# A change to a kernel

A Trainium2 kernel in raw Bass. Each change is traced through the code before it is run; then its result is given, and at the end why.

## The inputs

From the reference program:

~~~python
D_MODEL = 2048
BATCH = 1
SEQ = 256
DEPTH = 1
HEAD_DIM = 128
N_SB_HEADS = 8
N_NSA_HEADS = 8
N_NSA_KV = 2
NSA_GROUP = N_NSA_HEADS // N_NSA_KV
SB_WIDTH = N_SB_HEADS * HEAD_DIM
NSA_WIDTH = N_NSA_HEADS * HEAD_DIM
KV_WIDTH = N_NSA_KV * HEAD_DIM
MIX_WIDTH = SB_WIDTH + NSA_WIDTH
N_GATES = 3 * N_NSA_HEADS
IN_SPLITS = (SB_WIDTH, SB_WIDTH, SB_WIDTH, NSA_WIDTH, KV_WIDTH, KV_WIDTH, KV_WIDTH, KV_WIDTH, KV_WIDTH, KV_WIDTH, N_GATES)
IN_COLS = sum(IN_SPLITS)
Q_BLOCK = 128
CMP_BLOCK = 32
CMP_STRIDE = 16
CMP_HIDDEN = 256
SEL_BLOCK = 64
N_SELECT = 16
SEL_Q_CHUNK = 32
WINDOW = 512
N_BUCKETS = 32
MAX_DISTANCE = 128
PEER_HEADS = 8
PEER_N_KEYS = 128
PEER_N_EXPERTS = PEER_N_KEYS * PEER_N_KEYS
PEER_D_KEY = 256
PEER_TOPK = 16
PEER_TOKEN_CHUNK = 128
EPS = 1e-6
NEG = -1e30
BIG = 1e30
kernel_name = 'hybrid_sb_nsa_peer_layer'
_drawn_inputs = setup_inputs
def setup_inputs(seed: int = 0) -> dict:
    key = jax.random.key(seed)
    ks = jax.random.split(key, 19)
    f32 = jnp.float32
    L = DEPTH
    def nrm(k, shape, scale):
        return jax.random.normal(k, shape, f32) * scale
    def gain(k, shape):
        return 1.0 + 0.02 * jax.random.normal(k, shape, f32)
    return {
        'x': nrm(ks[0], (BATCH, SEQ, D_MODEL), 1.0),
        'norm1_g': gain(ks[1], (L, D_MODEL)),
        'w_in': nrm(ks[2], (L, D_MODEL, IN_COLS), D_MODEL ** -0.5),
        'cmp_pe': nrm(ks[3], (L, CMP_BLOCK, HEAD_DIM), 0.2),
        'cmp_k_w1': nrm(ks[4], (L, CMP_BLOCK * HEAD_DIM, CMP_HIDDEN), (CMP_BLOCK * HEAD_DIM) ** -0.5),
        'cmp_k_w2': nrm(ks[5], (L, CMP_HIDDEN, HEAD_DIM), CMP_HIDDEN ** -0.5),
        'cmp_v_w1': nrm(ks[6], (L, CMP_BLOCK * HEAD_DIM, CMP_HIDDEN), (CMP_BLOCK * HEAD_DIM) ** -0.5),
        'cmp_v_w2': nrm(ks[7], (L, CMP_HIDDEN, HEAD_DIM), CMP_HIDDEN ** -0.5),
        'q_norm_g': gain(ks[8], (L, HEAD_DIM)),
        'k_norm_g': gain(ks[9], (L, HEAD_DIM)),
        'rel_bias_table': nrm(ks[10], (N_BUCKETS, N_NSA_HEADS), 0.5),
        'sb_out_g': gain(ks[11], (L, SB_WIDTH)),
        'nsa_out_g': gain(ks[12], (L, NSA_WIDTH)),
        'w_out': nrm(ks[13], (L, MIX_WIDTH, D_MODEL), MIX_WIDTH ** -0.5),
        'norm2_g': gain(ks[14], (L, D_MODEL)),
        'peer_w_query': nrm(ks[15], (L, D_MODEL, PEER_HEADS * PEER_D_KEY), D_MODEL ** -0.5),
        'peer_sub_keys': nrm(ks[16], (L, PEER_HEADS, 2, PEER_N_KEYS, PEER_D_KEY // 2), (PEER_D_KEY // 2) ** -0.5),
        'peer_expert_u': nrm(ks[17], (L, PEER_N_EXPERTS, D_MODEL), D_MODEL ** -0.5),
        'peer_expert_v': nrm(ks[18], (L, PEER_N_EXPERTS, D_MODEL), 0.5),
    }
def setup_inputs(seed=0):
    import zlib
    import numpy as np
    out = dict(_drawn_inputs(seed))
    spreads = {}
    factors = {'q_norm_g': 3.388,
     'k_norm_g': 3.317,
     'sb_out_g': 28.928,
     'nsa_out_g': 29.453,
     'norm2_g': 16.037}
    for name, (base, spread) in spreads.items():
        noise = np.random.default_rng([zlib.crc32(name.encode()), seed]).standard_normal(out[name].shape)
        drawn = base * np.exp(spread * noise) if base else spread * noise
        out[name] = jnp.asarray(drawn.astype(out[name].dtype))
    for name, factor in factors.items():
        out[name] = (out[name] * factor).astype(out[name].dtype)
    return out
~~~

## The kernel

This version passes the check below. Parts that the changes do not touch are left out, as marked.

~~~python
from contextlib import ExitStack
import numpy as np
import concourse.bass as bass
from concourse import mybir
ALU = mybir.AluOpType
ACT = mybir.ActivationFunctionType
F32 = mybir.dt.float32
F32R = mybir.dt.float32r
U32 = mybir.dt.uint32
AX_X = mybir.AxisListType.X
P = 128
T = 256
D = 2048
TT = T // P
KC = D // P
HD = 128
NH = 8
NG = 2
GROUP = NH // NG
IN_COLS = 5656
EPS = 1e-6
NEG = -1e30
SCALE = HD ** -0.5
CMP_BLOCK, CMP_STRIDE, CMP_HIDDEN = 32, 16, 256
NC = (T - CMP_BLOCK) // CMP_STRIDE + 1
# ... lines 26 to 30 left out
COL_QSB, COL_KSB, COL_VSB, COL_Q = 0, 1024, 2048, 3072
COL_KCMP, COL_VCMP, COL_KSLC, COL_VSLC, COL_KWIN, COL_VWIN, COL_GATE = 4096, 4352, 4608, 4864, 5120, 5376, 5632
N_GATES = IN_COLS - COL_GATE
G_NORM1, G_NORM2, G_MIX, G_Q, G_K, G_PE = 0, 16, 32, 48, 49, 50
G_ALL = G_PE + CMP_BLOCK
RAW = 4
SPLIT = 2
STEP = 1024
CHUNK = 512
W_IN_CHUNKS = COL_GATE // CHUNK
STEPS_PER_CHUNK = D * CHUNK // P // STEP
TAIL_STEPS = 2
TAIL_K = KC // TAIL_STEPS
W_CHUNKS = D // CHUNK
CMP_STEPS = 2 * CMP_BLOCK * HD * CMP_HIDDEN // P // STEP
# ... lines 46 to 52 left out
RAW_CMP = RAW_IN + W_IN_CHUNKS * STEPS_PER_CHUNK
RAW_OUT = RAW_CMP + CMP_STEPS
RAW_QUERY = RAW_OUT + W_CHUNKS * STEPS_PER_CHUNK
RAW_U = RAW_QUERY + W_CHUNKS * STEPS_PER_CHUNK
RAW_V = RAW_U + E_STEPS
SP_IN = 0
SP_TAIL = SP_IN + W_IN_CHUNKS * STEPS_PER_CHUNK
SP_OUT = SP_TAIL + TAIL_STEPS
SP_QUERY = SP_OUT + W_CHUNKS * STEPS_PER_CHUNK
SP_U = SP_QUERY + W_CHUNKS * STEPS_PER_CHUNK
SP_V = SP_U + U_UNITS
CH_IN, CH_TAIL, CH_OUT = 0, W_IN_CHUNKS, W_IN_CHUNKS + 1
CH_QUERY = CH_OUT + W_CHUNKS
BIAS_W = 512
BESIDE = 3
BESIDE_STEPS = BESIDE * STEPS_PER_CHUNK
FIRST_BESIDE = W_IN_CHUNKS - BESIDE
ROUNDS = 2 * NH // 2
NE_T = NE // P
# ... lines 72 to 85 left out
def layer(nc, x, norm1_g, w_in, cmp_pe, cmp_k_w1, cmp_k_w2, cmp_v_w1, cmp_v_w2, q_norm_g, k_norm_g,
          rel_bias_table, sb_out_g, nsa_out_g, w_out, norm2_g, peer_w_query, peer_sub_keys,
          peer_expert_u, peer_expert_v, onehot, out):
    with ExitStack() as ctx:
# ... lines 90 to 92 left out
        def sem(name):
            if name not in sems:
                sems[name] = ctx.enter_context(nc.semaphore(name))
            return sems[name]
        x1_dram = nc.dram_tensor("x1_dram", [T, D], F32, kind="Internal").ap()
        bias_dram = nc.dram_tensor("bias_dram", [NH, P, BIAS_W + 1], F32, kind="Internal").ap()
        big = sb("big", [P, NE_T * T])
        raw = sb("raw", [P, RAW, STEP])
        split_hi = sb("split_hi", [P, SPLIT, STEP], F32R)
        split_lo = sb("split_lo", [P, SPLIT, STEP], F32R)
        ht = sb("ht", [P, KC, 2 * T], F32R)
        ident = sb("ident", [P, P])
# ... lines 105 to 112 left out
        ps = ctx.enter_context(nc.psum_tensor("ps", [P, 8, 512], F32))
        psf = ps[:, :, :].rearrange("p b n -> p (b n)")
# ... lines 115 to 119 left out
        ssq = tiny(8)
        x1_ssq = tiny(TT * W_CHUNKS)
        rstd = tiny(8)
        gates = tiny(TT * N_GATES)
        nssq = tiny(24)
        nrstd = tiny(24)
# ... lines 126 to 134 left out
        krstd = tiny(2)
# ... lines 136 to 142 left out
        X = part(TT * D).rearrange("p (t d) -> p t d", t=TT)
        A_PROJ = TT * D
        PROJ = part(TT * IN_COLS).rearrange("p (t n) -> p t n", t=TT)
        MIX = part(TT * D).rearrange("p (t d) -> p t d", t=TT)
        A_XN = A_PROJ + TT * IN_COLS + TT * D
        XN = part(TT * D).rearrange("p (t d) -> p t d", t=TT)
# ... lines 149 to 156 left out
        A_QT = at_big[0]
        QT = part(NH * T).rearrange("p (h n) -> p h n", h=NH)
        KT = part(2 * NG * T).rearrange("p (b g n) -> p b g n", b=2, g=NG)
        KVC = part(2 * NG * T).rearrange("p (b g n) -> p b g n", b=2, g=NG)
        W2S = part(512).rearrange("p (w n) -> p w n", w=4)
        neg_tri, neg_ones, before = part(P), part(P), part(P)
        cmp_p = KVC.rearrange("p b g n -> p (b g n)")[:, 0:16 * NC]
        SQ = big[:, A_QT:A_QT + 2048]
        SQK = big[:, A_QT + 2048:A_QT + 3072]
        gain_rows = MIX[:, 0, 1536:1536 + P]
        HG = big[:, A_XN:A_XN + 512].rearrange("p (v n) -> p v n", v=2)
        HGT = big[:, A_XN + 512:A_XN + 768].rearrange("p (w n) -> p w n", w=4)
# ... lines 169 to 174 stand in the diff
        tail_raw = MIX[:, 1, BIAS_W:BIAS_W + KC * N_GATES]
        ROWB = MIX[0:NH, 0, 0:BIAS_W]
        TABLE = MIX[0:N_BUCKETS, 0, 1024:1024 + NH]
        ONEHOT = MIX[0:N_BUCKETS, 1, 0:BIAS_W]
        Q = big[:, A_PROJ:A_PROJ + TT * D].rearrange("p (t d) -> p t d", t=TT)
# ... lines 180 to 183 left out
        S = part(4096).rearrange("p (t w n) -> p t w n", t=TT, w=HP)
# ... lines 185 to 210 left out
        raw_loaded = [sem(f"raw_loaded{i}") for i in range(RAW)]
        hi_done, split_done, split_free = sem("hi_done"), sem("split_done"), sem("split_free")
        acc_free = sem("acc_free")
# ... lines 214 to 219 stand in the diff
        @block.sync
        def _(sp):
            def load(slot, src, shape=None):
# ... lines 223 to 225 left out
                sp.dma_start(dst, src).then_inc(raw_loaded[slot], 16)
# ... lines 227 to 231 left out
            for t in range(TT):
                sp.dma_start(X[:, t, :], x_rows[:, t, :]).then_inc(sem(f"x_loaded{t}"), 16)
            for src, row, n in ((norm1_g[0], G_NORM1, 16), (norm2_g[0], G_NORM2, 16), (sb_out_g[0], G_MIX, 8),
                                (nsa_out_g[0], G_MIX + 8, 8), (q_norm_g[0], G_Q, 1), (k_norm_g[0], G_K, 1)):
                sp.dma_start(gain_rows[row:row + n, :], src.rearrange("(a n) -> a n", n=P)).then_inc(sem("gains_loaded"), 16)
# ... lines 237 to 239 left out
            sp.dma_start(W_TAIL, win_k[:, :, COL_GATE:IN_COLS]).then_inc(sem("tail_loaded"), 16)
# ... lines 241 to 245 left out
            for s in range(CMP_STEPS):
                if s < RAW:
                    sp.wait_ge(split_done, SP_TAIL - RAW + s + 1)
# ... lines 249 to 253 left out
            for s in range(RAW):
                sp.wait_ge(cmp_used, CMP_STEPS - RAW + s + 1)
                load(s, wout_k[:, 2 * s:2 * s + 2, 0:CHUNK], (2, CHUNK))
            for s in range(RAW, STEPS_PER_CHUNK):
                sp.wait_ge(split_done, SP_OUT + s - RAW + 1)
# ... lines 259 to 283 left out
            with sp.Fori(1, NE_T // 2) as pair:
                i = pair * 2
                for s in range(RAW):
                    sp.wait_ge(split_done, i * 2 + s - RAW + SP_V + 1)
# ... lines 288 to 296 left out
        def _(pool):
            made = sem("constants")
            pool.memset(ident[:], 0.0).then_inc(made, 1)
# ... lines 300 to 314 left out
            def power(n, v):
                pool.wait_ge(sem("mean_square"), n)
                pool.tensor_tensor(v, v, minus_half[0:v.shape[0], 0:v.shape[1]], ALU.pow).then_inc(sem("inverse_rms"), 1)
            power(1, rstd[:, 0:TT])
            pool.wait_ge(sem("rows_turned"), 1)
            pool.memset(MIX[:, :, 1024:2048], 0.0).then_inc(sem("nsa_cleared"), 1)
            pool.wait_ge(sem("bias_rows"), 1)
# ... lines 322 to 334 stand in the diff
        def _(act):
            act_step = sem("act_step")
            steps = [0]
            def link(ins):
                steps[0] += 1
                ins.then_inc(act_step, 1)
                act.wait_ge(act_step, steps[0])
            def loaded_at(slot, uses):
                act.wait_ge(raw_loaded[slot], 16 * uses)
            def hi_steps(uses0, n0, a, b):
                for s in range(a, b):
                    loaded_at(s % RAW, uses0 + (s // RAW + 1))
                    act.wait_ge(split_free, n0 + s + 1)
                    act.activation(split_hi[:, s % SPLIT, :], raw[:, s % RAW, :], ACT.Copy).then_inc(hi_done, 1)
# ... lines 349 to 375 stand in the diff
            act.preload_act_table_set("natural_log_exp_and_others")
            for n in range(BESIDE_STEPS):
                g = FIRST_BESIDE * STEPS_PER_CHUNK + n
                if n >= SPLIT:
                    loaded(act, g % RAW, RAW_IN + g)
                    act.wait_ge(split_free, SP_IN + g + 1)
                    act.activation(split_hi[:, g % SPLIT, :], raw[:, g % RAW, :], ACT.Copy).then_inc(hi_done, 1)
                b = n // 12
                if n % 12 == 1:
                    act.wait_ge(sem("sb_turned"), b + 1)
                    act.activation(QKT[:, :, 0:T], ps[:, 4:8, 0:T], ACT.Copy, scale=SCALE).then_inc(sem("sb_q"), 1)
                if n % 12 == 4:
                    act.wait_ge(sem("sb_z"), b + 1)
                    link(act.activation(T1, ps[:, 4:8, 0:384], ACT.Abs))
                    act.activation(T1f, T1f, ACT.Exp, scale=-1.0).then_inc(sem("sb_exp_abs"), 1)
# ... lines 391 to 393 left out
                if n % 12 == 9:
                    act.wait_ge(sem("sb_cumsum"), b + 1)
                    act.activation(T1, ps[:, 4:8, 0:384], ACT.Exp).then_inc(sem("sb_exp"), 1)
            act.wait_ge(sem("tail_loaded"), 16)
# ... lines 398 to 411 stand in the diff
            act.activation(HGT.rearrange("p w n -> p (w n)"), ps[:, 4, 0:256], ACT.Copy).then_inc(sem("hidden_t"), 1)
            def round_exp(r):
# ... lines 414 to 420 left out
            def round_turned(r):
# ... lines 422 to 424 left out
                act.activation(T2r[:, r % 2].rearrange("p b n -> p (b n)"), psf[:, 4 * 512:4 * 512 + 6 * P], ACT.Copy).then_inc(sem("ns_pt"), 1)
            for r in range(ROUNDS + 1):
                if r < ROUNDS:
                    round_exp(r)
                if r == 1:
                    act.wait_ge(sem("cmp_shifted"), 1)
# ... lines 431 to 450 stand in the diff
                for n in range(STEPS_PER_CHUNK):
                    hi_steps(c * 2 + RAW_QUERY // RAW, c * STEPS_PER_CHUNK + SP_QUERY, n, n + 1)
                    if n == 1 and c == 1:
                        act.wait_ge(sem("keys_turned"), 1)
                        act.activation(SKT.rearrange("p w n -> p (w n)"), psf[:, 4 * 512:8 * 512], ACT.Copy).then_inc(sem("keys_ready"), 1)
# ... lines 456 to 458 left out
            def unit_part(i, j, u):
                n = i * UNITS + j * UNITS + u
                act.wait_ge(u_turned, n + 1)
                act.wait_ge(split_free, n + SP_U - 1)
                act.activation(unit_hi[:, u * UNIT:(u + 1) * UNIT], ps[:, u, :], ACT.Copy).then_inc(hi_done, 1)
# ... lines 464 to 486 left out
            act.activation(PICK[:, 2], PICK[:, 2], ACT.Exp).then_inc(sem("best_exp"), 1)
# ... lines 488 to 515 left out
            def v_tile(i, j):
                act.wait_ge(split_free, i * 2 + 2 * j + SP_V)
                if j == 0:
                    act.wait_ge(sem("gates_built"), BUILD_STEPS + 2)
                act.activation(w_hi[:, j, :], WACT[:, bass.ds(i + j, 1), :].rearrange("p a c -> p (a c)"), ACT.Copy).then_inc(sem("w_hi_done"), 1)
                for f in range(2):
                    slot = 2 * j + f
                    act.wait_ge(raw_loaded[slot], i * 8 + 16 * (RAW_V // RAW + 1))
                    act.wait_ge(split_free, i * 2 + 2 * j + f + SP_V + 1)
                    act.activation(split_hi[:, f, :], raw[:, slot, :], ACT.Copy).then_inc(hi_done, 1)
# ... lines 526 to 530 left out
        def _(dve):
            dve_step = sem("dve_step")
            steps = [0]
            def link(ins):
                steps[0] += 1
                ins.then_inc(dve_step, 1)
                dve.wait_ge(dve_step, steps[0])
            def flag(name, n=1):
                dve.sem_inc(sem(name), n)
            def lo(slot, n, width=STEP):
                dve.wait_ge(hi_done, n + 1)
                dve.tensor_tensor(split_lo[:, slot % SPLIT, 0:width], raw[:, slot, 0:width],
                                  split_hi[:, slot % SPLIT, 0:width].bitcast(F32), ALU.subtract).then_inc(split_done, 1)
            norms = [0]
            def inverse_rms(dst, sums, n):
                norms[0] += 1
                dve.tensor_scalar(dst, sums, 1.0 / n, EPS, ALU.mult, ALU.add).then_inc(sem("mean_square"), 1)
                dve.wait_ge(sem("inverse_rms"), norms[0])
            def squares(src, dst, dump=None):
# ... lines 550 to 565 stand in the diff
            def bank_pair(parity, width):
                return ps[:, 2 * parity:2 * parity + 2, 0:width]
            def to_proj(c, parity, n_end):
                dve.wait_ge(split_free, n_end + 2)
                dve.tensor_copy(PROJ[:, :, bass.ds(c * CHUNK, CHUNK)], bank_pair(parity, CHUNK)).then_inc(acc_free, 1)
            dve.wait_ge(sem("x_loaded0"), 16)
# ... lines 572 to 578 stand in the diff
            dve.memset(ROWB[:, T + 1:BIAS_W], NEG).then_inc(sem("bias_rows"), 1)
            turned_lo(0, G_NORM1)
            for s in range(SPLIT):
                lo(s, SP_IN + s)
# ... lines 583 to 587 left out
            q_rows = PROJ[:, :, COL_Q:COL_Q + NH * HD]
            gate = gates.rearrange("p (t h r) -> p t h r", t=TT, r=3)
            def q_squares(t):
                return dve.tensor_tensor(SQ[:, t * 1024:(t + 1) * 1024], q_rows[:, t, :], q_rows[:, t, :], ALU.mult)
            def k_squares():
                for b, col in enumerate((COL_KSLC, COL_KWIN)):
# ... lines 594 to 608 stand in the diff
                        o = 16 + b * 4 + t * NG
                        ins = dve.tensor_tensor(v, v, nrstd[:, o:o + NG].unsqueeze(2).broadcast_to([P, NG, HD]), ALU.mult)
                ins.then_inc(sem("nsa_normed"), 1)
            def blocks():
                pe = gain_cols[:, G_PE:G_ALL].unsqueeze(2).broadcast_to([P, CMP_BLOCK, NC])
                dve.wait_ge(sem("blocks_cleared"), 2)
                for v in range(2):
                    for g in range(NG):
                        src = KVC[:, v, g, :]
                        windows = bass.AP(tensor=src.tensor, offset=src.offset, ap=[list(src.ap[0]), [1, CMP_BLOCK], [CMP_STRIDE, NC]])
                        dve.tensor_tensor(BLK[:, v, :, 32 * g:32 * g + NC], windows, pe, ALU.add).then_inc(sem("blocks_ready"), 1)
# ... lines 620 to 626 left out
            def sb_softplus(b):
                dve.wait_ge(sem("sb_ln"), b + 1)
                link(dve.scalar_tensor_tensor(out=T2, in0=ps[:, 4:8, 0:384], scalar=0.0, in1=T1, op0=ALU.max, op1=ALU.add))
                for v in diagonal(T2):
                    dve.tensor_tensor(v, v, mask4, ALU.mult).then_inc(sem("sb_softplus"), 1)
            def sb_weights(b):
                dve.wait_ge(sem("sb_exp"), b + 1)
                for v in diagonal(T1):
                    dve.scalar_tensor_tensor(out=v, in0=v, scalar=1.0, in1=mask4, op0=ALU.min, op1=ALU.mult).then_inc(sem("sb_a"), 1)
            def sb_out(b):
                dve.wait_ge(sem("sb_pv"), b + 1)
                dve.tensor_copy(MIX[:, :, b * 512:(b + 1) * 512].rearrange("p t (h d) -> p h t d", h=4),
                                ps[:, 4:6, :].rearrange("p b (h t d) -> p (b h) t d", h=2, t=TT)).then_inc(sem("sb_out"), 1)
# ... lines 640 to 646 left out
            for n in range(BESIDE_STEPS):
# ... lines 648 to 656 left out
                    sb_softplus(b)
                if n % 12 == 9:
                    sb_weights(b)
# ... lines 660 to 667 stand in the diff
                dve.wait_ge(hi_done, SP_TAIL + s + 1)
                w = TAIL_K * N_GATES
                dve.tensor_tensor(split_lo[:, s, 0:w], tail_raw[:, s * w:(s + 1) * w],
                                  split_hi[:, s, 0:w].bitcast(F32), ALU.subtract).then_inc(split_done, 1)
            dve.wait_ge(sem("kvc_ready"), 1)
            blocks()
# ... lines 674 to 689 stand in the diff
                    dve.wait_ge(sem("ns_p_turned"), r - 1)
                for h in range(2):
                    for t in range(TT):
# ... lines 693 to 698 left out
                dve.tensor_scalar(round_neg[:, r % 2], round_max[:, r % 2], -1.0, None, ALU.mult).then_inc(sem("ns_shifted"), 1)
# ... lines 700 to 721 left out
            dve.tensor_tensor(KCV[0:NC, 0], KCV[0:NC, 0], krstd[0:NC].unsqueeze(2).broadcast_to([NC, NG, HD]), ALU.mult).then_inc(sem("kc_ready"), 1)
            round_scores(1)
            dve.wait_ge(sem("kc_turned"), 1)
            dve.tensor_scalar(KCT.rearrange("p g n -> p (g n)"), ps[:, 4, 256:288], gain_cols[:, G_K:G_K + 1], SCALE, ALU.mult, ALU.mult).then_inc(sem("kct_ready"), 1)
# ... lines 726 to 736 left out
            dve.tensor_tensor(cpr, cpr, row_max.unsqueeze(2).broadcast_to([P, 16, NC]), ALU.subtract).then_inc(sem("cmp_shifted"), 1)
            for r in range(2, ROUNDS + 2):
# ... lines 739 to 741 left out
                if r == 3:
                    dve.wait_ge(sem("cmp_exp"), 1)
                    link(dve.tensor_reduce(row_sum, cpr, AX_X, ALU.add))
                    link(dve.reciprocal(row_sum, row_sum))
                    rs = row_sum.rearrange("p (h t) -> p h t", t=TT)
# ... lines 747 to 755 stand in the diff
                ins = dve.scalar_tensor_tensor(out=v, in0=psf[:, 2048 + n * P:2048 + (n + 1) * P],
# ... lines 757 to 769 stand in the diff
                dve.tensor_tensor(v, v, bank_pair((CH_OUT + c) % 2, CHUNK), ALU.add).then_inc(sem("x1_ready"), 1)
                dve.wait_ge(sem("x1_ready"), c + 1)
                dve.sem_inc(acc_free, 1)
                for t in range(TT):
                    ins = squares(v[:, t, :], x1_ssq[:, t * W_CHUNKS + c:t * W_CHUNKS + c + 1],
                                  XN[:, 0, t * CHUNK:(t + 1) * CHUNK])
# ... lines 776 to 782 stand in the diff
            for s in range(SPLIT):
                lo(s, SP_QUERY + s)
# ... lines 785 to 791 stand in the diff
                dve.tensor_copy(Q[:, :, c * CHUNK:(c + 1) * CHUNK], bank_pair((CH_QUERY + c) % 2, CHUNK)).then_inc(acc_free, 1)
            def scores_out(c):
                dve.wait_ge(sem("scores"), c + 1)
# ... lines 795 to 805 left out
            dve.wait_ge(sem("scores_read"), W_CHUNKS)
            def unit_part(i, j, u):
                dve.wait_ge(hi_done, i * UNITS + j * UNITS + u + SP_U + 1)
                dve.tensor_tensor(unit_lo[:, u * UNIT:(u + 1) * UNIT], ps[:, u, :],
                                  unit_hi[:, u * UNIT:(u + 1) * UNIT].bitcast(F32), ALU.subtract).then_inc(split_done, 1)
            def s_sum_of(i, j):
                dve.wait_ge(split_free, i * UNITS + (j + 1) * UNITS + SP_U + 2)
# ... lines 813 to 815 left out
                dve.tensor_tensor(s_sum[:, j % 2, :], s_sum[:, j % 2, :], ps[:, 4 + j % 2, T:2 * T], ALU.add).then_inc(sem("s_summed"), 1)
# ... lines 817 to 961 left out
            with dve.Fori(0, NE_T // 2) as pair:
                i = pair * 2
                for j in range(2):
# ... lines 965 to 967 left out
                    for f in range(2):
                        dve.wait_ge(hi_done, i * 2 + 2 * j + f + SP_V + 1)
                        dve.tensor_tensor(split_lo[:, f, :], raw[:, 2 * j + f, :],
                                          split_hi[:, f, :].bitcast(F32), ALU.subtract).then_inc(split_done, 1)
            dve.wait_ge(sem("x1_loaded"), 16)
            dve.wait_ge(split_free, SP_V + E_STEPS + 2)
            for t in range(TT):
# ... lines 975 to 985 stand in the diff
                pe.wait_ge(split_done, n + 1)
                for j, k in enumerate(ks):
                    w_h = split_hi[:, slot, j * width:(j + 1) * width]
                    w_l = split_lo[:, slot, j * width:(j + 1) * width]
                    for t in range(TT):
                        h_h = ht[:, k, t * P:(t + 1) * P]
                        h_l = ht[:, k, T + t * P:T + (t + 1) * P]
                        pe.matmul(acc[t], h_h, w_h, start=k == 0, stop=False)
                        pe.matmul(acc[t], h_h, w_l, start=False, stop=False)
                        ins = pe.matmul(acc[t], h_l, w_h, start=False, stop=k == KC - 1)
                ins.then_inc(split_free, 1)
            def rows_turned_lo(use, s):
                pe.wait_ge(sem("ht_lo"), KC * use + max(2 * s + 2, 4))
            def gemm_chunk(ch, parity, n0, use):
                pe.wait_ge(acc_free, ch + 1)
                acc = [ps[:, 2 * parity + t, :] for t in range(TT)]
                for s in range(STEPS_PER_CHUNK):
                    if parity == (CH_IN, CH_OUT, CH_QUERY)[use] % 2:
                        rows_turned_lo(use, s)
                    gemm_step(acc, s % SPLIT, (2 * s, 2 * s + 1), CHUNK, n0 + s, s == STEPS_PER_CHUNK - 1)
# ... lines 1006 to 1028 left out
            def sb_values(b):
                pe.wait_ge(sem("sb_a"), 2 * b + 2)
                for h in range(4):
                    c = COL_VSB + (4 * b + h) * HD
                    o = ps[:, 4 + h // 2, (h % 2) * T:(h % 2 + 1) * T]
                    pe.matmul(o[:, 0:P], T1[:, h, 0:P], PROJ[:, 0, c:c + HD], start=True, stop=True)
# ... lines 1035 to 1043 stand in the diff
                        l = CMP_L * s + j
                        ins = pe.matmul(ps[0:64, v, 0:CMP_HIDDEN], BLK[:, v, l, :], raw[:, g % RAW, j * CMP_HIDDEN:(j + 1) * CMP_HIDDEN],
                                        start=l == 0, stop=l == CMP_BLOCK - 1)
                    ins.then_inc(cmp_used, 1)
# ... lines 1048 to 1051 left out
            pe.sem_inc(split_free, 2)
            pe.wait_ge(sem("constants"), 11)
            pe.wait_ge(sem("gains_loaded"), 16 * 7)
            pe.transpose(psf[:, 0:G_ALL], gain_rows[0:G_ALL, :], ident[0:G_ALL, 0:G_ALL]).then_inc(sem("gains_turned"), 1)
            pe.wait_ge(sem("table_loaded"), 32)
# ... lines 1057 to 1063 stand in the diff
                gemm_chunk(c + 1, 1, c * STEPS_PER_CHUNK + STEPS_PER_CHUNK + SP_IN, 0)
            for n in range(BESIDE_STEPS):
                g = FIRST_BESIDE * STEPS_PER_CHUNK + n
                c, s = g // STEPS_PER_CHUNK, g % STEPS_PER_CHUNK
                if s == 0:
                    pe.wait_ge(acc_free, c + 1)
                b = n // 12
                if n % 12 == 0:
                    if b:
                        pe.wait_ge(sem("sb_out"), b)
# ... lines 1074 to 1082 left out
                if n == BESIDE_STEPS - 2:
                    for v, col in enumerate((COL_KCMP, COL_VCMP)):
                        for g2 in range(NG):
                            ins = turn_head(6 + v, g2 * T, col + g2 * HD)
# ... lines 1087 to 1107 stand in the diff
                for h in range(2):
                    hh = 2 * (r % 4) + h
# ... lines 1110 to 1120 left out
            def round_values(r):
# ... lines 1122 to 1124 left out
                for h in range(2):
                    c = (COL_VSLC, COL_VWIN)[r // 4] + (2 * (r % 4) + h) // GROUP * HD
                    o = ps[:, 6 + r % 2, h * T:(h + 1) * T]
                    pe.matmul(o[:, 0:P], T2r[:, r % 2, 3 * h, :], PROJ[:, 0, c:c + HD], start=True, stop=True)
                    pe.matmul(o[:, P:T], T2r[:, r % 2, 3 * h + 1, :], PROJ[:, 0, c:c + HD], start=True, stop=False)
# ... lines 1130 to 1136 stand in the diff
            ins.then_inc(sem("hidden_turned"), 1)
            pe.wait_ge(sem("k_ready"), 1)
            round_scores(0)
# ... lines 1140 to 1166 left out
            for b in range(16):
                ins = pe.transpose(psf[0:NC, b * P:(b + 1) * P], cmp_p[:, b * NC:(b + 1) * NC], ident[:, :])
            ins.then_inc(sem("cmp_p_turned"), 1)
            pe.wait_ge(sem("cmp_pt"), 1)
            pe.wait_ge(sem("ns_out"), ROUNDS)
# ... lines 1172 to 1183 stand in the diff
                    for t in range(TT):
                        ins = pe.transpose(psf[:, 4 * 512 + w * T + t * P:4 * 512 + w * T + (t + 1) * P],
                                           Q[:, t, (4 * c + w) * P:(4 * c + w + 1) * P], ident[:, :])
# ... lines 1187 to 1197 left out
            for c in range(1, W_CHUNKS):
                pe.wait_ge(acc_free, CH_QUERY + c + 1)
                for n in range(STEPS_PER_CHUNK):
                    if n == 0 and c == 1:
                        pe.wait_ge(sem("keys_loaded"), 16)
                        pe.wait_ge(sem("ht_lo"), 3 * KC)
# ... lines 1204 to 1227 left out
            def u_tile(i, j, last=False):
                for u in range(UNITS):
# ... lines 1230 to 1234 left out
                    acc = ps[:, 4 + j % 2, :]
# ... lines 1236 to 1270 left out
            def v_tile(i, j, first, last):
                pe.wait_ge(sem("w_lo_done"), i + j + 1)
                for f in range(2):
                    pe.wait_ge(split_done, i * 2 + 2 * j + f + SP_V + 1)
                    for t in range(TT):
                        g_h = w_hi[:, j, t * P:(t + 1) * P]
                        g_l = w_lo[:, j, t * P:(t + 1) * P]
                        for c in range(2):
                            acc = ps[:, 4 * t + 2 * f + c, :]
# ... lines 1280 to 1314 left out
~~~

## The check

Each version is built for the chip and then run in the instruction-level simulator with its race detector on. The run must end, and the outputs must be finite and agree with the reference within bounds. A version can fail by a data race, a semaphore race, a deadlock, NaN or inf, wrong values, a read of memory that it has not written, or a refusal by the build. The simulator fills memory that was never written with NaN and refuses most reads of bytes that still belong to an earlier tile.

## Change 1, to the kernel above

~~~diff
--- before.py
+++ after.py
@@ -169,6 +169,7 @@
         KCV = big[:, A_XN + 768:A_XN + 1280].rearrange("p (v g n) -> p v g n", v=2, g=NG)
         KCT = big[:, A_XN + 1280:A_XN + 1312].rearrange("p (g n) -> p g n", g=NG)
         KSQ = big[:, A_XN + 1312:A_XN + 1568].rearrange("p (g n) -> p g n", g=NG)
+        GATES_T = big[0:N_GATES, A_XN + 1312:A_XN + 1568]
         BLK = PROJ[:, :, 0:CMP_BLOCK * 64].rearrange("p v (l n) -> p v l n", l=CMP_BLOCK)
         PCT = PROJ[:, 0, 0:2048].rearrange("p (b n) -> p b n", b=16)
         W_TAIL = MIX[:, 1, BIAS_W:BIAS_W + KC * N_GATES].rearrange("p (k n) -> p k n", k=KC)
@@ -214,6 +215,8 @@
         u_turned = sem("u_turned")
         cmp_used = sem("cmp_used")
         x1_stored, out_stored = sem("x1_stored"), sem("out_stored")
+        def turned_at(use, k):
+            return (2 * KC // 4 + k % 4) * T if use == 1 and k < KC // 2 else k * T
         def loaded(eng, slot, g):
             eng.wait_ge(raw_loaded[slot], 16 * (g // RAW + 1))
         block = ctx.enter_context(nc.Block())
@@ -322,13 +325,15 @@
             pool.dma_start(bias_dram[:, :, 0:BIAS_W], ROWB.unsqueeze(1).broadcast_to([NH, P, BIAS_W])).then_inc(sem("bias_stored"), 16)
             pool.wait_ge(sem("bias_stored"), 16)
             pool.dma_start(BIAS, bass.AP(tensor=bias_dram.tensor, offset=P, ap=[[BIAS_W, P], [P * (BIAS_W + 1), NH], [1, 384]])).then_inc(sem("bias_loaded"), 16)
+            power(2, nrstd[:, 0:TT * NH])
             pool.wait_ge(sem("sb_turned"), 2)
             for v in range(2):
                 pool.memset(PROJ[:, v, 0:CMP_BLOCK * 64], 0.0).then_inc(sem("blocks_cleared"), 1)
-            power(2, nrstd)
-            power(3, krstd[0:NC])
-            power(4, rstd[:, 0:2 * TT])
-            power(5, rstd[:, 0:TT])
+            power(3, nrstd[:, TT * NH:24])
+            power(4, rstd[:, 0:TT])
+            power(5, krstd[0:NC])
+            power(6, rstd[:, TT:2 * TT])
+            power(7, rstd[:, 0:TT])
             pool.wait_ge(sem("picks_turned"), 1)
             pool.memset(WACT[:, ROUTE_TILES:NE_T, :], 1.0).then_inc(sem("gates_cleared"), 1)
         @block.scalar
@@ -349,27 +354,25 @@
             def hi_product(raw0, n0, chunks):
                 with act.Fori(0, chunks) as c:
                     hi_steps(c * 2 + raw0 // RAW, c * STEPS_PER_CHUNK + n0, SPLIT, STEPS_PER_CHUNK + SPLIT)
-            def turned_hi(use, gain0):
-                for k in range(KC):
+            def turned_hi(use, gain0, k0=0, k1=KC):
+                for k in range(k0, k1):
                     if k % 2 == 0:
                         act.wait_ge(sem("rows_turned"), (KC // 2) * use + k // 2 + 1)
-                    act.activation(ht[:, k, 0:T], psf[:, k * T:(k + 1) * T], ACT.Copy,
+                    o = turned_at(use, k)
+                    act.activation(ht[:, k, 0:T], psf[:, o:o + T], ACT.Copy,
                                    scale=gain_cols[:, gain0 + k:gain0 + k + 1]).then_inc(sem("ht_hi"), 1)
             def squares(src, dst):
                 act.activation(XN[:, 1, 0:src.shape[1]], src, ACT.Square, accum_out=dst).then_inc(sem("act_squares"), 1)
-            def scale_rows(use, n, src, parts):
-                w = D // parts
+            def scale_rows(n, src, a=0, b=D, r=1):
                 act.wait_ge(sem("inverse_rms"), n)
-                for h in range(parts):
-                    act.activation(XN[:, 1, h * w:(h + 1) * w], src[:, 1, h * w:(h + 1) * w], ACT.Copy,
-                                   scale=rstd[:, parts + h:parts + h + 1]).then_inc(sem("rows_normed"), 1)
+                act.activation(XN[:, 1, a:b], src[:, 1, a:b], ACT.Copy, scale=rstd[:, r:r + 1]).then_inc(sem("rows_normed"), 1)
             act.wait_ge(sem("x_loaded1"), 16)
             squares(X[:, 1, :], ssq[:, 1:2])
             act.wait_ge(sem("gains_turned"), 1)
             link(act.activation(gain_cols[:], psf[:, 0:G_ALL], ACT.Copy))
             act.sem_inc(sem("gains_ready"), 1)
             act.wait_ge(sem("act_squares"), 1)
-            scale_rows(0, 1, X, 1)
+            scale_rows(1, X)
             turned_hi(0, G_NORM1)
             hi_steps(RAW_IN // RAW, SP_IN, 0, SPLIT)
             hi_product(RAW_IN, SP_IN, FIRST_BESIDE)
@@ -398,14 +401,17 @@
             for s in range(TAIL_STEPS):
                 act.wait_ge(split_free, SP_TAIL + s + 1)
                 act.activation(split_hi[:, s, 0:TAIL_K * N_GATES], tail_raw[:, s * TAIL_K * N_GATES:(s + 1) * TAIL_K * N_GATES], ACT.Copy).then_inc(hi_done, 1)
-            act.wait_ge(acc_free, 2 + CH_TAIL + 1)
-            act.activation(gates.rearrange("p (t n) -> p t n", t=TT), PROJ[:, :, COL_GATE:IN_COLS], ACT.Exp, scale=-1.0).then_inc(sem("gate_exp"), 1)
+            act.wait_ge(split_free, SP_OUT + 2)
+            act.activation(GATES_T, ps[0:N_GATES, 2, 0:T], ACT.Exp, scale=-1.0).then_inc(sem("gate_exp"), 1)
             def q_out(b):
                 act.wait_ge(sem("q_turned"), b + 1)
                 act.activation(QT.rearrange("p h n -> p (h n)")[:, b * 1024:(b + 1) * 1024], psf[:, 6 * 512:8 * 512], ACT.Copy,
                                scale=gain_cols[:, G_Q:G_Q + 1]).then_inc(sem("q_ready"), 1)
             q_out(0)
+            scale_rows(4, MIX, 0, D // 2, 1)
+            turned_hi(1, G_MIX, 0, 4)
             q_out(1)
+            turned_hi(1, G_MIX, 4, 8)
             act.wait_ge(cmp_used, CMP_STEPS)
             act.activation(HG[0:64], ps[0:64, 0:2, 0:CMP_HIDDEN], ACT.Gelu_apprx_tanh).then_inc(sem("hidden"), 1)
             act.wait_ge(sem("hidden_turned"), 1)
@@ -431,20 +437,26 @@
                     act.activation(cmp_p, cmp_p, ACT.Exp).then_inc(sem("cmp_exp"), 1)
                 if r:
                     round_turned(r - 1)
+                if r == 4:
+                    hi_steps(RAW_OUT // RAW, SP_OUT, 0, SPLIT)
             act.wait_ge(sem("cmp_p_turned"), 1)
             act.activation(PCT[0:NC].rearrange("p b n -> p (b n)"), psf[0:NC, 0:2048], ACT.Copy).then_inc(sem("cmp_pt"), 1)
             def queries_turned(c):
                 act.wait_ge(sem("pq_turned"), c + 1)
                 act.activation(PQT.rearrange("p w n -> p (w n)")[:, c * 1024:(c + 1) * 1024],
                                psf[:, 4 * 512:6 * 512], ACT.Copy).then_inc(sem("pq_ready"), 1)
+            hi_steps(RAW_OUT // RAW, SP_OUT, SPLIT, SPLIT + 1)
             act.wait_ge(sem("nsa_out"), 1)
             squares(MIX[:, 1, 1024:2048], ssq[:, 3:4])
+            hi_steps(RAW_OUT // RAW, SP_OUT, SPLIT + 1, SPLIT + 2)
             act.wait_ge(sem("act_squares"), 2)
-            hi_steps(RAW_OUT // RAW, SP_OUT, 0, SPLIT)
-            scale_rows(1, 4, MIX, 2)
-            turned_hi(1, G_MIX)
-            hi_product(RAW_OUT, SP_OUT, W_CHUNKS)
-            scale_rows(2, 5, X, 1)
+            scale_rows(6, MIX, D // 2, D, 3)
+            turned_hi(1, G_MIX, KC // 2, KC)
+            hi_steps(RAW_OUT // RAW, SP_OUT, SPLIT + 2, STEPS_PER_CHUNK)
+            for c in range(1, W_CHUNKS):
+                hi_steps(c * 2 + RAW_OUT // RAW, c * STEPS_PER_CHUNK + SP_OUT, 0, STEPS_PER_CHUNK)
+            hi_steps(RAW_QUERY // RAW, SP_QUERY, 0, SPLIT)
+            scale_rows(7, X)
             turned_hi(2, G_NORM2)
             hi_steps(RAW_QUERY // RAW, SP_QUERY, SPLIT, STEPS_PER_CHUNK)
             for c in range(1, W_CHUNKS):
@@ -550,16 +562,14 @@
                 if dump is None:
                     dump = XN[:, 0, 0:src.shape[1]]
                 return dve.tensor_tensor_reduce(dump, src, src, 1.0, 0.0, ALU.mult, ALU.add, dst)
-            def scale_rows(src, parts):
-                w = D // parts
-                for h in range(parts):
-                    dve.tensor_scalar(XN[:, 0, h * w:(h + 1) * w], src[:, 0, h * w:(h + 1) * w],
-                                      rstd[:, h:h + 1], None, ALU.mult).then_inc(sem("rows_normed"), 1)
-            def turned_lo(use, gain0):
-                for k in range(KC):
+            def scale_rows(src, a=0, b=D, r=0):
+                dve.tensor_scalar(XN[:, 0, a:b], src[:, 0, a:b], rstd[:, r:r + 1], None, ALU.mult).then_inc(sem("rows_normed"), 1)
+            def turned_lo(use, gain0, k0=0, k1=KC):
+                for k in range(k0, k1):
+                    o = turned_at(use, k)
                     if k % 2 == 0:
                         dve.wait_ge(sem("ht_hi"), KC * use + k + 2)
-                    dve.scalar_tensor_tensor(out=ht[:, k, T:2 * T], in0=psf[:, k * T:(k + 1) * T],
+                    dve.scalar_tensor_tensor(out=ht[:, k, T:2 * T], in0=psf[:, o:o + T],
                                              scalar=gain_cols[:, gain0 + k:gain0 + k + 1],
                                              in1=ht[:, k, 0:T].bitcast(F32), op0=ALU.mult,
                                              op1=ALU.subtract).then_inc(sem("ht_lo"), 1)
@@ -572,7 +582,7 @@
             link(squares(X[:, 0, :], ssq[:, 0:1]))
             dve.wait_ge(sem("act_squares"), 1)
             inverse_rms(rstd[:, 0:TT], ssq[:, 0:TT], D)
-            scale_rows(X, 1)
+            scale_rows(X)
             dve.memset(s_sum[:], 0.0).then_inc(acc_free, 2)
             dve.wait_ge(sem("bias_mm"), 1)
             link(dve.tensor_copy(ROWB[:, 0:T + 1], ps[0:NH, 7, 0:T + 1]))
@@ -594,15 +604,15 @@
                     k_rows = PROJ[:, :, col:col + NG * HD]
                     ins = dve.tensor_tensor(SQK[:, b * 512:(b + 1) * 512].rearrange("p (t n) -> p t n", t=TT), k_rows, k_rows, ALU.mult)
                 link(ins)
-            def nsa_scales():
-                link(dve.tensor_reduce(nssq, big[:, A_QT:A_QT + 3072].rearrange("p (h d) -> p h d", d=HD), AX_X, ALU.add))
+            def nsa_scales(a, b):
+                link(dve.tensor_reduce(nssq[:, a:b], big[:, A_QT + a * HD:A_QT + b * HD].rearrange("p (h d) -> p h d", d=HD), AX_X, ALU.add))
                 norms[0] += 1
-                dve.tensor_scalar(nrstd, nssq, 1.0 / HD, EPS, ALU.mult, ALU.add).then_inc(sem("mean_square"), 1)
-            def nsa_norm():
+                dve.tensor_scalar(nrstd[:, a:b], nssq[:, a:b], 1.0 / HD, EPS, ALU.mult, ALU.add).then_inc(sem("mean_square"), 1)
+            def q_norm(t):
+                v = q_rows[:, t, :].rearrange("p (h d) -> p h d", d=HD)
+                dve.tensor_tensor(v, v, nrstd[:, t * NH:(t + 1) * NH].unsqueeze(2).broadcast_to([P, NH, HD]), ALU.mult)
+            def k_norm():
                 dve.wait_ge(sem("inverse_rms"), norms[0])
-                for t in range(TT):
-                    v = q_rows[:, t, :].rearrange("p (h d) -> p h d", d=HD)
-                    dve.tensor_tensor(v, v, nrstd[:, t * NH:(t + 1) * NH].unsqueeze(2).broadcast_to([P, NH, HD]), ALU.mult)
                 for b, col in enumerate((COL_KSLC, COL_KWIN)):
                     for t in range(TT):
                         v = PROJ[:, t, col:col + NG * HD].rearrange("p (g d) -> p g d", d=HD)
@@ -660,8 +670,17 @@
                 if n == 11:
                     dve.wait_ge(sem("bias_loaded"), 16)
                     sb_out(0)
-                if n in (14, 15):
-                    q_squares(n - 14)
+                if n == 2:
+                    dve.wait_ge(acc_free, 2 + FIRST_BESIDE)
+                    q_squares(0)
+                if n == 3:
+                    link(q_squares(1))
+                if n == 4:
+                    nsa_scales(0, TT * NH)
+                if n == 7:
+                    dve.wait_ge(sem("inverse_rms"), norms[0])
+                if n in (7, 8):
+                    q_norm(n - 7)
             dve.wait_ge(sem("cv_turned"), 1)
             dve.tensor_copy(KVC.rearrange("p b g n -> p (b g n)"), psf[:, 6 * 512:8 * 512]).then_inc(sem("kvc_ready"), 1)
             for s in range(TAIL_STEPS):
@@ -674,16 +693,26 @@
             to_proj(W_IN_CHUNKS - 1, (W_IN_CHUNKS - 1) % 2, SP_TAIL)
             dve.wait_ge(acc_free, 2 + W_IN_CHUNKS)
             k_squares()
-            nsa_scales()
-            dve.wait_ge(split_free, SP_OUT + 2)
-            dve.tensor_copy(PROJ[:, :, COL_GATE:IN_COLS], bank_pair(CH_TAIL % 2, N_GATES)).then_inc(acc_free, 1)
-            nsa_norm()
+            nsa_scales(TT * NH, 24)
             sb_out(1)
             dve.wait_ge(sem("gate_exp"), 1)
-            link(dve.tensor_scalar(gates, gates, 1.0, None, ALU.add))
-            link(dve.reciprocal(gates, gates))
+            link(dve.tensor_scalar(GATES_T, GATES_T, 1.0, None, ALU.add))
+            dve.reciprocal(GATES_T, GATES_T).then_inc(sem("gates_ready"), 1)
+            k_norm()
+            dve.wait_ge(sem("sb_out"), 2)
+            for t in range(TT):
+                ins = squares(MIX[:, t, 0:1024], ssq[:, t:t + 1], XN[:, t, 0:1024])
+            link(ins)
+            norms[0] += 1
+            dve.tensor_scalar(rstd[:, 0:TT], ssq[:, 0:TT], 2.0 / D, EPS, ALU.mult, ALU.add).then_inc(sem("mean_square"), 1)
+            dve.wait_ge(sem("gates_turned"), 1)
+            dve.tensor_copy(gates, ps[:, 2, T:T + TT * N_GATES]).then_inc(acc_free, 1)
+            dve.wait_ge(acc_free, 2 + CH_TAIL + 1)
             dve.wait_ge(sem("k_turned"), 1)
             dve.tensor_scalar(KT.rearrange("p b g n -> p (b g n)"), psf[:, 2 * 512:4 * 512], gain_cols[:, G_K:G_K + 1], SCALE, ALU.mult, ALU.mult).then_inc(sem("k_ready"), 1)
+            dve.wait_ge(sem("inverse_rms"), norms[0])
+            scale_rows(MIX, 0, D // 2, 0)
+            turned_lo(1, G_MIX, 0, 8)
             def round_scores(r):
                 dve.wait_ge(sem("ns_s"), r + 1)
                 if r >= 2:
@@ -747,9 +776,9 @@
                     cf = coef.rearrange("p (h t) -> p h t", t=TT)
                     link(dve.tensor_tensor(cf, rs, gate[:, :, :, 0].rearrange("p t h -> p h t"), ALU.mult))
                     link(dve.tensor_scalar(cf[:, :, 0], cf[:, :, 0], has_block, None, ALU.mult))
-                    for t in range(TT):
-                        ins = squares(MIX[:, t, 0:1024], ssq[:, 2 * t:2 * t + 1], PROJ[:, 1, t * 1024:(t + 1) * 1024])
-                    link(ins)
+                if r == 7:
+                    for n in range(SPLIT):
+                        lo(n, SP_OUT + n)
             dve.wait_ge(sem("cmp_pv"), 1)
             for n in range(16):
                 v = MIX[:, n % TT, 1024 + n // TT * HD:1024 + (n // TT + 1) * HD]
@@ -757,13 +786,15 @@
                                                scalar=coef[:, n:n + 1], in1=v, op0=ALU.mult, op1=ALU.add)
             link(ins)
             flag("nsa_out")
-            link(squares(MIX[:, 0, 1024:2048], ssq[:, 1:2]))
+            link(squares(MIX[:, 0, 1024:2048], ssq[:, 2:3]))
             dve.wait_ge(sem("act_squares"), 2)
-            for s in range(SPLIT):
-                lo(s, SP_OUT + s)
-            inverse_rms(rstd[:, 0:2 * TT], ssq[:, 0:2 * TT], D // 2)
-            scale_rows(MIX, 2)
-            turned_lo(1, G_MIX)
+            norms[0] += 1
+            dve.tensor_scalar(rstd[:, TT:2 * TT], ssq[:, TT:2 * TT], 2.0 / D, EPS, ALU.mult, ALU.add).then_inc(sem("mean_square"), 1)
+            lo(SPLIT, SP_OUT + SPLIT)
+            dve.wait_ge(sem("inverse_rms"), norms[0])
+            scale_rows(MIX, D // 2, D, 2)
+            lo(SPLIT + 1, SP_OUT + SPLIT + 1)
+            turned_lo(1, G_MIX, KC // 2, KC)
             def to_x1(c):
                 dve.wait_ge(split_free, SP_OUT + (c + 1) * STEPS_PER_CHUNK + 2)
                 v = X[:, :, c * CHUNK:(c + 1) * CHUNK]
@@ -776,7 +807,7 @@
                 if c == W_CHUNKS - 1:
                     link(ins)
             for c in range(W_CHUNKS):
-                for s in range(0 if c else SPLIT, STEPS_PER_CHUNK):
+                for s in range(0 if c else SPLIT + 2, STEPS_PER_CHUNK):
                     lo(s % RAW, SP_OUT + c * STEPS_PER_CHUNK + s)
                     if s == 1 and c:
                         to_x1(c - 1)
@@ -785,7 +816,7 @@
             to_x1(W_CHUNKS - 1)
             link(dve.tensor_reduce(ssq[:, 0:TT], x1_ssq.rearrange("p (t c) -> p t c", t=TT), AX_X, ALU.add))
             inverse_rms(rstd[:, 0:TT], ssq[:, 0:TT], D)
-            scale_rows(X, 1)
+            scale_rows(X)
             turned_lo(2, G_NORM2)
             def to_q(c):
                 dve.wait_ge(split_free, SP_QUERY + (c + 1) * STEPS_PER_CHUNK + 2)
@@ -975,11 +1006,12 @@
                 dve.tensor_tensor(X1[:, t, :], X1[:, t, :], psf[:, t * D:(t + 1) * D], ALU.add).then_inc(sem("out_ready"), 1)
         @block.tensor
         def _(pe):
-            def turn_rows(use):
-                pe.wait_ge(sem("rows_normed"), (2, 6, 8)[use])
-                for k in range(KC):
+            def turn_rows(use, normed, k0=0, k1=KC):
+                pe.wait_ge(sem("rows_normed"), normed)
+                for k in range(k0, k1):
                     for t in range(TT):
-                        ins = pe.transpose(psf[:, k * T + t * P:k * T + (t + 1) * P], XN[:, t, k * P:(k + 1) * P], ident[:, :])
+                        o = turned_at(use, k) + t * P
+                        ins = pe.transpose(psf[:, o:o + P], XN[:, t, k * P:(k + 1) * P], ident[:, :])
                     if k % 2:
                         ins.then_inc(sem("rows_turned"), 1)
             def gemm_step(acc, slot, ks, width, n, last):
@@ -1035,9 +1067,9 @@
                     pe.matmul(o[:, P:T], T1[:, h, P:T], PROJ[:, 0, c:c + HD], start=True, stop=False)
                     ins = pe.matmul(o[:, P:T], T1[:, h, T:T + P], PROJ[:, 1, c:c + HD], start=False, stop=True)
                 ins.then_inc(sem("sb_pv"), 1)
-            def compress(v):
+            def compress(v, a, b):
                 pe.wait_ge(sem("blocks_ready"), 2 * v + 2)
-                for s in range(CMP_STEPS // 2):
+                for s in range(a, b):
                     g = v * CMP_STEPS // 2 + s
                     loaded(pe, g % RAW, RAW_CMP + g)
                     for j in range(CMP_L):
@@ -1057,7 +1089,7 @@
             pe.matmul(ps[0:NH, 7, :], TABLE, ONEHOT, start=True, stop=True).then_inc(sem("bias_mm"), 1)
             pe.wait_ge(sem("gains_ready"), 1)
             pe.wait_ge(sem("bias_rows"), 1)
-            turn_rows(0)
+            turn_rows(0, 2)
             with pe.Fori(0, FIRST_BESIDE // 2) as pair:
                 c = pair * 2
                 gemm_chunk(c, 0, c * STEPS_PER_CHUNK + SP_IN, 0)
@@ -1087,21 +1119,39 @@
                     ins.then_inc(sem("cv_turned"), 1)
             pe.wait_ge(acc_free, CH_TAIL + 1)
             for s in range(TAIL_STEPS):
-                gemm_step([ps[:, 2 + t, 0:N_GATES] for t in range(TT)], s % SPLIT,
-                          range(TAIL_K * s, TAIL_K * (s + 1)), N_GATES, SP_TAIL + s, s == TAIL_STEPS - 1)
+                pe.wait_ge(split_done, SP_TAIL + s + 1)
+                for j in range(TAIL_K):
+                    k = TAIL_K * s + j
+                    w_h = split_hi[:, s, j * N_GATES:(j + 1) * N_GATES]
+                    w_l = split_lo[:, s, j * N_GATES:(j + 1) * N_GATES]
+                    acc = ps[0:N_GATES, 2, 0:T]
+                    pe.matmul(acc, w_h, ht[:, k, 0:T], start=k == 0, stop=False)
+                    pe.matmul(acc, w_h, ht[:, k, T:2 * T], start=False, stop=False)
+                    ins = pe.matmul(acc, w_l, ht[:, k, 0:T], start=False, stop=k == KC - 1)
+                ins.then_inc(split_free, 1)
             pe.wait_ge(acc_free, 2 + W_IN_CHUNKS)
-            compress(0)
+            compress(0, 0, 4)
+            pe.wait_ge(sem("gates_ready"), 1)
+            for t in range(TT):
+                ins = pe.transpose(ps[:, 2, T + t * N_GATES:T + (t + 1) * N_GATES], GATES_T[:, t * P:(t + 1) * P], ident[0:N_GATES, 0:N_GATES])
+            ins.then_inc(sem("gates_turned"), 1)
+            pe.wait_ge(sem("kvc_ready"), 1)
             pe.wait_ge(sem("nsa_normed"), 1)
-            pe.wait_ge(sem("kvc_ready"), 1)
             turn_queries(0)
             pe.wait_ge(acc_free, 2 + CH_TAIL + 1)
             for b, col in enumerate((COL_KSLC, COL_KWIN)):
                 for g in range(NG):
                     ins = turn_head(2 + b, g * T, col + g * HD)
             ins.then_inc(sem("k_turned"), 1)
+            compress(0, 4, 8)
+            pe.wait_ge(sem("sb_out"), 2)
+            turn_rows(1, 4, 0, 4)
             pe.wait_ge(sem("q_ready"), 1)
             turn_queries(1)
-            compress(1)
+            compress(1, 0, 4)
+            pe.wait_ge(sem("ht_lo"), KC + 4)
+            turn_rows(1, 4, 4, 8)
+            compress(1, 4, 8)
             def round_scores(r):
                 if r >= 2:
                     pe.wait_ge(sem("ns_shifted"), r - 1)
@@ -1130,7 +1180,7 @@
                     ins = pe.matmul(o[:, P:T], T2r[:, r % 2, 3 * h + 2, :], PROJ[:, 1, c:c + HD], start=False, stop=True)
                 ins.then_inc(sem("ns_pv"), 1)
             pe.wait_ge(sem("hidden"), 1)
-            pe.wait_ge(sem("sb_out"), 2)
+            pe.wait_ge(sem("ht_lo"), KC + 8)
             for v in range(2):
                 for f in range(2):
                     ins = pe.transpose(ps[:, 4, (2 * v + f) * 64:(2 * v + f + 1) * 64], HG[0:64, v, f * P:(f + 1) * P], ident[0:64, 0:64])
@@ -1172,12 +1222,16 @@
             for b in range(16):
                 ins = pe.matmul(psf[:, 2048 + b * P:2048 + (b + 1) * P], PCT[0:NC, b, :], KCV[0:NC, 1, b // TT // GROUP, :], start=True, stop=True)
             ins.then_inc(sem("cmp_pv"), 1)
-            turn_rows(1)
-            with pe.Fori(0, W_CHUNKS // 2) as pair:
-                c = pair * 2
-                gemm_chunk(c + CH_OUT, CH_OUT % 2, c * STEPS_PER_CHUNK + SP_OUT, 1)
-                gemm_chunk(c + CH_OUT + 1, 1 - CH_OUT % 2, c * STEPS_PER_CHUNK + STEPS_PER_CHUNK + SP_OUT, 1)
-            turn_rows(2)
+            acc = [ps[:, 2 * (CH_OUT % 2) + t, :] for t in range(TT)]
+            for n in range(STEPS_PER_CHUNK):
+                if n == 3:
+                    pe.wait_ge(sem("nsa_out"), 1)
+                    turn_rows(1, 6, KC // 2, KC)
+                pe.wait_ge(sem("ht_lo"), KC + 2 * n + 2)
+                gemm_step(acc, n % SPLIT, (2 * n, 2 * n + 1), CHUNK, SP_OUT + n, n == STEPS_PER_CHUNK - 1)
+            for c in range(1, W_CHUNKS):
+                gemm_chunk(CH_OUT + c, (CH_OUT + c) % 2, c * STEPS_PER_CHUNK + SP_OUT, 1)
+            turn_rows(2, 8)
             def turn_chunk(c):
                 pe.wait_ge(acc_free, 2 + CH_QUERY + c + 1)
                 for w in range(4):
~~~

### Trace

1. Hunks in order.
- GATES_T: alias of `big`, 24 partitions, `A_XN + 1312:1568`, the columns of KSQ.
- `turned_at`: for use 1 and k<8, psf columns 2048..3071 (banks 4, 5).
- Pool: seven `power` calls instead of five, one ahead of the `sb_turned` wait.
- ACT: `turned_hi` ranges, one-piece `scale_rows`, gates exponential from bank 2 into GATES_T, output-projection `hi_steps` spread out.
- DVE: `turned_lo` ranges, Q norm moved to n=2..8, gates finished transposed, first-half MIX norm moved before the rounds, `lo` at r==7.
- PE: ranged `turn_rows`, tail product with operands swapped into `ps[0:24,2,0:256]`, split `compress`, gate transposes, unrolled first output chunk.

2. Inverse-RMS numbering. DVE raises `mean_square` for: X (1), Q (2, n==4), K (3), first MIX half (4), krstd (5, its lines left out, untouched), second half (6), X1 (7). Pool targets match: `nrstd[:,0:16]`, `nrstd[:,16:24]`, `rstd[:,0:2]`, krstd, `rstd[:,2:4]`, `rstd[:,0:2]`. ACT waits 4, 6, 7. Could `power(2)` block the memsets needed by `blocks()`? DVE reaches n==4 without `blocks_cleared`; the bias DMA ahead of it on Pool depends on early work. Closed.

3. Q norm. W_IN_CHUNKS=11, FIRST_BESIDE=8. Q columns 3072..4095 are chunks 6 and 7. `dve.wait_ge(acc_free, 2 + FIRST_BESIDE)` needs 10, so chunks 0..7 copied. Chunk 7's `to_proj` inside the beside loop is left out. DVE raises that count itself, so n==2 would stall if the copy came later. Its wait is on the steps before n_end, and the analogous `to_x1` sits at s==1; the exact line cannot be confirmed. SQ spans `A_QT:A_QT+2048`, QT's own columns, unwritten by ACT until `q_turned`. `link(q_squares(1))` precedes the reduce; n==7 waits for `inverse_rms` 2. PE reads Q only after `nsa_normed`, raised by the later `k_norm` on the same in-order DVE. K slices: 16*128=2048 to 3072 is SQK, and `o = 16 + b*4 + t*NG` matches.

4. Tail product. `pe.matmul(acc, w_h, ht[:, k, 0:T]...)`: stationary [128,24], moving [128,256], output [24,256], 1 KiB of bank 2. Terms are w_h·h_h, w_h·h_l, w_l·h_h, so the transposed gates. start only at k=0, stop at k=15, one group in the bank; nothing else starts there before ACT reads. Both steps raise `split_free`; with the initial 2 it reaches SP_OUT+2, which is exactly ACT's wait. Bank 2 was free: acc_free 12 means chunk 9 copied.

5. Gates. ACT writes GATES_T; DVE waits `gate_exp`, links the add, the reciprocal raises `gates_ready`. PE transposes two [24,128] pieces to `ps[:,2,256:304]`, each with a 24×24 identity. The accumulator half has already been read, so clearing bits loses nothing (the Trainium skill's PSUM page says only the bits are cleared, not the data). DVE copies 48 columns, layout t·24+n, the same as `gates`. That increment takes acc_free from 13 to 14, and both PE (`2 + CH_TAIL + 1`=14) and DVE wait for 14. ACT's bank-2 read and PE's transposes are ordered through DVE: no collision.

6. Does GATES_T hit live bytes? Its columns are XN[:,0,1312:1568]; the MIX squares dump and first scaling touch only 0:1024. KSQ is written by DVE after the `gates_turned` wait. Any scratch of the stick-breaking heads in left-out parts would be finished only if `sb_values(1)` precedes the tail on PE; that line is left out, though DVE's `sb_out(1)` needs it.

7. `sb_out(1)` writes MIX[:, :, 512:1024], overlapping `tail_raw` at 512:896. The old `split_free` wait before it is gone. Is ACT's read of `tail_raw` finished? DVE waited `hi_done` SP_TAIL+s+1 for both steps and itself read `tail_raw`. Closed.

8. First-half turn. PE waits `sb_out` 2, so banks 4, 5 are evacuated, then `rows_normed` 4 (2 earlier + DVE + ACT). k=0,1 fill bank 4, and k=2,3 bank 5; `rows_turned` rises at odd k, so ACT reads only a completed bank; DVE waits for ht_hi 18 and 20, after ACT has left that bank. Before k=4..7 reuse the banks PE waits `ht_lo` KC+4. HG transposes in bank 4 wait `ht_lo` KC+8. `compress(0)` is split, but its group is in bank 0, and the intervening transposes write banks 2, 3, 6 and 7, so no bits of it are cleared.

9. ht overwrite: ACT's `turned_hi(1,…)` comes after its `split_free` SP_OUT+2 wait, so the tail, last reader of the old ht, is done. DVE's low half waits on ht_hi.

10. XN aliases. HG (0:512) is written by ACT after `rows_turned` 12, so after PE read XN for k<8. HGT and KCV are later. The second-half dump and scaling over 768:1568 come after DVE's `cmp_pv` wait, the last KCV read.

11. Wait cycle in the middle. PE: `compress(0,0,4)` needs loads 0..3, which wait only on `split_done`; then `gates_ready`, which needs ACT's exponential and the finished tail only. `turn_queries(0)`, k turn, `compress(0,4,8)` with loads released by `cmp_used` 1..4; `rows_normed` 4 needs ACT past `q_out(0)` and DVE past `k_turned`, both already issued. `q_out(1)` needs `turn_queries(1)`, before PE's `ht_lo` 20. ht_lo 20 needs ACT k<4, which precedes `q_out(1)`. No cycle.

12. First output chunk. ACT at r==4 fills high slots 0, 1 (split_free SP_OUT+1, +2, met). DVE does low at r==7. PE after `cmp_pv` runs n=0, 1 into banks 0, 1; the dropped acc_free wait (13) is covered by the earlier 14, and ACT's read of banks 0..3 by `cmp_pt`. ACT step 2 waits split_free SP_OUT+3 (n=0 done), then `nsa_out`; step 3 waits SP_OUT+4 (n=1 done). DVE low 2 follows; PE n=2 runs. At n=3 PE waits `nsa_out` and `rows_normed` 6, turns k=8..15 into banks 4..7, whose products DVE has read. ht_lo needs: n=3 24, n=4 26, n=7 32. ACT then takes steps 4..7, DVE from `SPLIT + 2`. Counts per chunk stay eight; query steps 0, 1 are supplied by ACT's extra `hi_steps`. Closed.

13. Later chunks: chunk 1 uses banks 2, 3, acc_free 14 met; chunk 2 needs 15 from `to_x1(0)`, chunk 3 needs 16. `turn_rows(2, 8)` matches two more increments. `turned_at` for use 2 is k*T as before.

14. Numerics: `2.0 / D` equals 1/(D/2); rstd columns 0, 1 serve first-half rows t=0, 1 and columns 2, 3 the second half, with ssq columns alike. Gain index G_MIX+k is unchanged.

15. Forecast. No fault appears in the printed lines. The riskiest new access is the reuse of banks 4, 5 for early turning, closed by `pe.wait_ge(sem("ht_lo"), KC + 4)` and KC + 8. Residual risk lies in the left-out beside-loop lines and aliases of XN.

Verdict before the run: it passes the check (chance of passing: 83 in 100).

### Result

The version passed the check.

## Why change 1 passed

A near version failed with a data race:

~~~text
RaceCondition: Single-core race (core 0)
READ(big) without proper synchronization with prior op WRITE(big) which is DVE instruction #97, but this READ is only synchronized with DVE instructions through #95.
Prior Instruction I-1696 : DVE TensorCopy wait:S[split_free]>=66 out=[dt.float32@big_set+7680:[[32768, 128], [5656, 2], [1, 512]]] in=[dt.float32@ps_set+1024:[[4096, 128], [1, 1024]]]  update:S[acc_free]++1
Current Instruction I-1701 : DVE TensorTensor out=[dt.float32@big_set+27696:[[32768, 128], [1, 1024]]] in=[dt.float32@big_set+7168:[[32768, 128], [1, 1024]], dt.float32@big_set+7168:[[32768, 128], [1, 1024]]] op=AluOpType.mult 
~~~

From that version to this one:

~~~diff
--- before.py
+++ after.py
@@ -672,4 +672,5 @@
                     sb_out(0)
                 if n == 2:
+                    dve.wait_ge(acc_free, 2 + FIRST_BESIDE)
                     q_squares(0)
                 if n == 3:
~~~

The place where change 1 could most easily break is the early Q square. The change moves `q_squares` from `n in (14, 15)` to `n == 2` and `n == 3`, close behind the copy of the last Q chunk. Q fills columns 3072 to 4095 of PROJ, which are chunks 6 and 7.

`to_proj` raises `acc_free` once per chunk, on top of 2 from the `s_sum` memset. `dve.wait_ge(acc_free, 2 + FIRST_BESIDE)` therefore waits for 10, which needs the completion of all of chunks 0 to 7.

The near version lacks only that wait. Its message names I-1696, the TensorCopy that writes `big_set+7680` (4096 + 3584, chunk 7) and raises `acc_free`. It also names I-1701, the multiply that reads 1024 columns from `big_set+7168` (4096 + 3072). The overlap is 7680 to 8191. The read was ordered only through DVE instruction #95, while the write is #97.

The rule comes from the message, and the VectorE page of the Trainium skill agrees: the pipeline drain does not make a same-engine read-after-write safe without a semaphore. At the old place a later wait likely covered the read; those lines are left out. Neither version was run on a chip.

The trace in hindsight. The forecast was right. Step 11 is false in one word: `gates_ready` does not need "only" the exponential and the tail, since DVE's reciprocal also stands behind its waits in `blocks()` (`blocks_cleared`) and `sb_out(1)` (`sb_pv`); the pass shows that these are met. Step 3 decided it: it counted 10 and drew "so chunks 0..7 copied". It then weighed that wait only as a possible stall. It did not ask what the read would meet without it, and step 15 ranked the reuse of banks 4 and 5 as riskiest instead.

The near run's message settles step 3's doubt: chunk 7's copy, I-1696, stands before the multiply, I-1701, so the wait can be met. The pass settles, for the simulator, the left-out beside-loop lines in steps 3 and 6 and the XN aliases in step 15. Step 6 on KSQ and step 11 on loads released by `cmp_used` rested partly on left-out lines.

To carry over. When a VectorE read is moved closer behind a VectorE write of the same SBUF bytes, check for a semaphore wait or an explicit drain between them that covers that write's completion; queue order alone does not cover it.
